# Query broadcast for the decode samples regrouped into two batches of four, with one PSUM bank per row tile, and the front-end schedule rearranged around it

A Trainium2 kernel in raw Bass, reviewed for correctness before it was run.

## The reference

~~~python
import jax, jax.numpy as jnp
from jax import lax
import numpy as np
D_MODEL = 1024
BATCH = 1
SEQ = 512
DEPTH = 1
DEC_BATCH = 8
DEC_SEQ = 1
PAST_LEN = 4096
PAGE_SIZE = 128
SB_HEADS = 8
SB_HEAD_DIM = 64
SB_WIDTH = SB_HEADS * SB_HEAD_DIM
SB_BLOCK = 128
SB_BIAS_HI = -2.0
SB_BIAS_LO = -10.0
GLA_HEADS = 4
GLA_DK = 64
GLA_DV = 128
GLA_KW = GLA_HEADS * GLA_DK
GLA_VW = GLA_HEADS * GLA_DV
GLA_GATE_RANK = 16
GLA_GATE_TAU = 16.0
GLA_CHUNK = 64
PEER_HEADS = 8
PEER_N_KEYS = 128
PEER_N_EXPERTS = PEER_N_KEYS * PEER_N_KEYS
PEER_TOPK = 16
PEER_QDIM = 256
PEER_HALF = PEER_QDIM // 2
PEER_BLOCK = 256
PLE_DIM = 256
RMS_EPS = 1e-6
_IN_SIZES = (SB_WIDTH, SB_WIDTH, SB_WIDTH,
             GLA_KW, GLA_KW, GLA_VW, GLA_VW,
             GLA_GATE_RANK,
             D_MODEL, D_MODEL)
IN_COLS = sum(_IN_SIZES)
_IN_SPLITS = tuple(int(s) for s in np.cumsum(_IN_SIZES)[:-1])
kernel_name = 'hybrid_stickbreak_gla_peer_step'
def rmsnorm(x, g):
    xf = x.astype(jnp.float32)
    y = xf * lax.rsqrt(jnp.mean(xf * xf, axis=-1, keepdims=True) + RMS_EPS)
    return (y * g.astype(jnp.float32)).astype(x.dtype)
def sb_attend(q, k_segs, v_segs, q_off, k_pos, bias):
    b, tq, h, d = q.shape
    qb = min(SB_BLOCK, tq)
    nq = -(-tq // qb)
    qp = jnp.pad(q, ((0, 0), (0, nq * qb - tq), (0, 0), (0, 0)))
    q_blocks = qp.reshape(b, nq, qb, h, d).transpose(1, 0, 2, 3, 4)
    pos_blocks = (q_off + jnp.arange(nq * qb)).reshape(nq, qb)
    split_pts = [int(s) for s in np.cumsum([kk.shape[1] for kk in k_segs])[:-1]]
    scale = d ** -0.5
    bias_f = bias.astype(jnp.float32)[None, :, None, None]
    def one_block(args):
        qblk, pblk = args
        z = jnp.concatenate([jnp.einsum('bqhd,bkhd->bhqk', qblk, kk) for kk in k_segs],
                            axis=-1).astype(jnp.float32) * scale + bias_f
        mask = k_pos[None, :] < pblk[:, None]
        log_beta = jax.nn.log_sigmoid(z)
        log_keep = jnp.where(mask, jax.nn.log_sigmoid(-z), 0.0)
        later = lax.cumsum(log_keep, axis=3, reverse=True) - log_keep
        w = jnp.where(mask, jnp.exp(log_beta + later), 0.0).astype(qblk.dtype)
        ws = jnp.split(w, split_pts, axis=-1)
        return sum(jnp.einsum('bhqk,bkhd->bqhd', wi, vi) for wi, vi in zip(ws, v_segs))
    out = lax.map(one_block, (q_blocks, pos_blocks))
    return out.transpose(1, 0, 2, 3, 4).reshape(b, nq * qb, h, d)[:, :tq]
def gla_scan(q, k, v, log_a, s0):
    b, t, h, dk = q.shape
    dv = v.shape[-1]
    c = min(GLA_CHUNK, t)
    n = -(-t // c)
    pad = ((0, 0), (0, n * c - t), (0, 0), (0, 0))
    def blocks(a):
        a = jnp.pad(a.astype(jnp.float32), pad)
        return a.reshape(b, n, c, h, a.shape[-1]).transpose(1, 0, 3, 2, 4)
    causal = jnp.tril(jnp.ones((c, c), dtype=bool))
    def step(s, inp):
        qc, kc, vc, ac = inp
        cum = jnp.cumsum(ac, axis=2)
        o = jnp.einsum('bhtd,bhde->bhte', qc * jnp.exp(cum), s)
        diff = jnp.where(causal[:, :, None], cum[:, :, :, None, :] - cum[:, :, None, :, :], -jnp.inf)
        scores = jnp.einsum('bhtd,bhtsd,bhsd->bhts', qc, jnp.exp(diff), kc)
        o = o + jnp.einsum('bhts,bhse->bhte', scores, vc)
        last = cum[:, :, -1:, :]
        s = jnp.exp(last[:, :, 0, :])[..., None] * s + jnp.einsum('bhsd,bhse->bhde', kc * jnp.exp(last - cum), vc)
        return s, o
    s_fin, o = lax.scan(step, s0.astype(jnp.float32), (blocks(q), blocks(k), blocks(v), blocks(log_a)))
    o = o.transpose(1, 0, 3, 2, 4).reshape(b, n * c, h, dv)[:, :t]
    return o.astype(v.dtype), s_fin
def peer(x, w_q, sub_keys, expert_u, expert_v):
    t, d = x.shape
    blk = min(PEER_BLOCK, t)
    nb = -(-t // blk)
    xb = jnp.pad(x, ((0, nb * blk - t), (0, 0))).reshape(nb, blk, d)
    def one_block(xc):
        q = (xc @ w_q).reshape(blk, PEER_HEADS, 2, PEER_HALF)
        s = jnp.einsum('thcd,hcnd->thcn', q, sub_keys).astype(jnp.float32)
        s1, i1 = lax.top_k(s[:, :, 0], PEER_TOPK)
        s2, i2 = lax.top_k(s[:, :, 1], PEER_TOPK)
        cand = (s1[..., :, None] + s2[..., None, :]).reshape(blk, PEER_HEADS, PEER_TOPK * PEER_TOPK)
        top_s, top_c = lax.top_k(cand, PEER_TOPK)
        e = (jnp.take_along_axis(i1, top_c // PEER_TOPK, axis=-1) * PEER_N_KEYS
             + jnp.take_along_axis(i2, top_c % PEER_TOPK, axis=-1))
        g = jax.nn.softmax(top_s, axis=-1)
        act = jax.nn.gelu(jnp.einsum('td,thkd->thk', xc, expert_u[e]).astype(jnp.float32), approximate=False)
        return jnp.einsum('thk,thkd->td', (g * act).astype(xc.dtype), expert_v[e])
    y = lax.map(one_block, xb)
    return y.reshape(nb * blk, d)[:t]
def trunk_layer(h, p, q_off, past_k, past_v, s0, norm1_g, w_in, b_gate, qa_norm_g, ka_norm_g, sb_bias,
                w_alpha, b_alpha, ob_norm_g, w_up_a, w_up_b, w_o, norm2_g, w_peer_q, peer_sub_keys,
                expert_u, expert_v, norm3_g, w_ple, w_ple_gate):
    bsz, t, _ = h.shape
    xn = rmsnorm(h, norm1_g)
    z = xn @ w_in
    qa, ka, va, qb, kb, vb, rb, ab, gza, gzb = jnp.split(z, _IN_SPLITS, axis=-1)
    qa = rmsnorm(qa.reshape(bsz, t, SB_HEADS, SB_HEAD_DIM), qa_norm_g)
    ka = rmsnorm(ka.reshape(bsz, t, SB_HEADS, SB_HEAD_DIM), ka_norm_g)
    va = va.reshape(bsz, t, SB_HEADS, SB_HEAD_DIM)
    new_pos = q_off + jnp.arange(t)
    if past_k is None:
        k_segs, v_segs, k_pos = (ka,), (va,), new_pos
    else:
        k_segs, v_segs = (past_k, ka), (past_v, va)
        k_pos = jnp.concatenate([jnp.arange(past_k.shape[1]), new_pos])
    ya = sb_attend(qa, k_segs, v_segs, q_off, k_pos, sb_bias).reshape(bsz, t, SB_WIDTH)
    qb = qb.reshape(bsz, t, GLA_HEADS, GLA_DK) * (GLA_DK ** -0.5)
    kb = kb.reshape(bsz, t, GLA_HEADS, GLA_DK)
    vb = vb.reshape(bsz, t, GLA_HEADS, GLA_DV)
    log_a = (jax.nn.log_sigmoid((ab @ w_alpha + b_alpha).astype(jnp.float32)) / GLA_GATE_TAU
             ).reshape(bsz, t, GLA_HEADS, GLA_DK)
    ob, s_new = gla_scan(qb, kb, vb, log_a, s0)
    yb = rmsnorm(ob, ob_norm_g).reshape(bsz, t, GLA_VW) * jax.nn.silu(rb)
    ga = jax.nn.sigmoid(gza + b_gate[0])
    gb = jax.nn.sigmoid(gzb + b_gate[1])
    h = h + (ga * (ya @ w_up_a) + gb * (yb @ w_up_b)) @ w_o
    h = h + peer(rmsnorm(h, norm2_g).reshape(bsz * t, D_MODEL), w_peer_q, peer_sub_keys,
                 expert_u, expert_v).reshape(bsz, t, D_MODEL)
    h = h + (p @ w_ple) * jax.nn.sigmoid(rmsnorm(h, norm3_g) @ w_ple_gate)
    return h, ka, va, s_new
def setup_inputs(seed: int = 0) -> dict:
    key = jax.random.key(seed)
    ks = jax.random.split(key, 32)
    f = jnp.float32
    n_pages = PAST_LEN // PAGE_SIZE
    n_used = DEC_BATCH * n_pages
    n_pool = n_used + n_used // 4
    def nrm(k, shape, scale):
        return jax.random.normal(k, shape, f) * scale
    def gain(k, shape):
        return 1.0 + 0.02 * jax.random.normal(k, shape, f)
    page_table = jax.random.permutation(ks[7], n_pool)[:n_used].reshape(DEC_BATCH, n_pages).astype(jnp.int32)
    sb_bias = (jnp.linspace(SB_BIAS_HI, SB_BIAS_LO, SB_HEADS, dtype=f)[None, :]
               + nrm(ks[27], (DEPTH, SB_HEADS), 0.1))
    return {
        'x_prompt': nrm(ks[0], (BATCH, SEQ, D_MODEL), 1.0),
        'x_sample': nrm(ks[1], (DEC_BATCH, DEC_SEQ, D_MODEL), 1.0),
        'p_prompt': nrm(ks[2], (DEPTH, BATCH, SEQ, PLE_DIM), 1.0),
        'p_sample': nrm(ks[3], (DEPTH, DEC_BATCH, DEC_SEQ, PLE_DIM), 1.0),
        'cache_k': nrm(ks[4], (DEPTH, n_pool, PAGE_SIZE, SB_HEADS, SB_HEAD_DIM), 1.0),
        'cache_v': nrm(ks[5], (DEPTH, n_pool, PAGE_SIZE, SB_HEADS, SB_HEAD_DIM), 1.0),
        'state_gla': nrm(ks[6], (DEPTH, DEC_BATCH, GLA_HEADS, GLA_DK, GLA_DV), 0.3),
        'page_table': page_table,
        'norm1_g': gain(ks[8], (DEPTH, D_MODEL)),
        'w_in': nrm(ks[9], (DEPTH, D_MODEL, IN_COLS), D_MODEL ** -0.5),
        'b_gate': nrm(ks[10], (DEPTH, 2, D_MODEL), 0.1),
        'qa_norm_g': gain(ks[11], (DEPTH, SB_HEAD_DIM)),
        'ka_norm_g': gain(ks[12], (DEPTH, SB_HEAD_DIM)),
        'sb_bias': sb_bias,
        'w_alpha': nrm(ks[13], (DEPTH, GLA_GATE_RANK, GLA_KW), GLA_GATE_RANK ** -0.5),
        'b_alpha': nrm(ks[14], (DEPTH, GLA_KW), 0.1),
        'ob_norm_g': gain(ks[15], (DEPTH, GLA_DV)),
        'w_up_a': nrm(ks[16], (DEPTH, SB_WIDTH, D_MODEL), SB_WIDTH ** -0.5),
        'w_up_b': nrm(ks[17], (DEPTH, GLA_VW, D_MODEL), GLA_VW ** -0.5),
        'w_o': nrm(ks[18], (DEPTH, D_MODEL, D_MODEL), D_MODEL ** -0.5),
        'norm2_g': gain(ks[19], (DEPTH, D_MODEL)),
        'w_peer_q': nrm(ks[20], (DEPTH, D_MODEL, PEER_HEADS * PEER_QDIM), D_MODEL ** -0.5),
        'peer_sub_keys': nrm(ks[21], (DEPTH, PEER_HEADS, 2, PEER_N_KEYS, PEER_HALF), PEER_HALF ** -0.5),
        'expert_u': nrm(ks[22], (DEPTH, PEER_N_EXPERTS, D_MODEL), D_MODEL ** -0.5),
        'expert_v': nrm(ks[23], (DEPTH, PEER_N_EXPERTS, D_MODEL), 0.25),
        'norm3_g': gain(ks[24], (DEPTH, D_MODEL)),
        'w_ple': nrm(ks[25], (DEPTH, PLE_DIM, D_MODEL), PLE_DIM ** -0.5),
        'w_ple_gate': nrm(ks[26], (DEPTH, D_MODEL, D_MODEL), D_MODEL ** -0.5),
    }
def reference(x_prompt, x_sample, p_prompt, p_sample, cache_k, cache_v, state_gla, page_table,
              norm1_g, w_in, b_gate, qa_norm_g, ka_norm_g, sb_bias, w_alpha, b_alpha, ob_norm_g, w_up_a,
              w_up_b, w_o, norm2_g, w_peer_q, peer_sub_keys, expert_u, expert_v, norm3_g, w_ple, w_ple_gate):
    dec_b, n_pages = page_table.shape
    past_len = n_pages * PAGE_SIZE
    hp, hs = x_prompt, x_sample
    kp_l, vp_l, sp_l, ks_l, vs_l, ss_l = [], [], [], [], [], []
    for i in range(DEPTH):
        lw = (norm1_g[i], w_in[i], b_gate[i], qa_norm_g[i], ka_norm_g[i], sb_bias[i], w_alpha[i], b_alpha[i],
              ob_norm_g[i], w_up_a[i], w_up_b[i], w_o[i], norm2_g[i], w_peer_q[i], peer_sub_keys[i],
              expert_u[i], expert_v[i], norm3_g[i], w_ple[i], w_ple_gate[i])
        s0 = jnp.zeros((hp.shape[0], GLA_HEADS, GLA_DK, GLA_DV), jnp.float32)
        hp, kp, vp, sp = trunk_layer(hp, p_prompt[i], 0, None, None, s0, *lw)
        past_k = cache_k[i][page_table].reshape(dec_b, past_len, SB_HEADS, SB_HEAD_DIM)
        past_v = cache_v[i][page_table].reshape(dec_b, past_len, SB_HEADS, SB_HEAD_DIM)
        hs, ksn, vsn, ssn = trunk_layer(hs, p_sample[i], past_len, past_k, past_v, state_gla[i], *lw)
        kp_l.append(kp); vp_l.append(vp); sp_l.append(sp)
        ks_l.append(ksn); vs_l.append(vsn); ss_l.append(ssn)
    return (hp, hs, jnp.stack(kp_l), jnp.stack(vp_l), jnp.stack(sp_l),
            jnp.stack(ks_l), jnp.stack(vs_l), jnp.stack(ss_l))
_drawn_inputs = setup_inputs
def setup_inputs(seed=0):
    import zlib
    import numpy as np
    out = dict(_drawn_inputs(seed))
    spreads = {}
    factors = {'b_gate': 3.259,
     'qa_norm_g': 8.0,
     'ka_norm_g': 3.092,
     'ob_norm_g': 3.773,
     'norm2_g': 3.327,
     'norm3_g': 177.901}
    for name, (base, spread) in spreads.items():
        noise = np.random.default_rng([zlib.crc32(name.encode()), seed]).standard_normal(out[name].shape)
        drawn = base * np.exp(spread * noise) if base else spread * noise
        out[name] = __import__('jax').numpy.asarray(drawn.astype(out[name].dtype))
    for name, factor in factors.items():
        out[name] = (out[name] * factor).astype(out[name].dtype)
    return out
~~~

## The kernel before

This version failed with a data race:

~~~text
PsumBankConflict: PSUM bank conflict (core 0): PE WRITE(bank6) and the earlier PE WRITE(bank6) both use PSUM bank 6, partitions 0-31, and nothing orders them: the earlier instruction is PE instruction #66 and engine PE is only synchronized with PE instructions through #57. PSUM collision: two Tensor Engine matmuls from different row tiles (stationary operands at SBUF partitions 0 and 32, tiling mode 32x128) write the same PSUM bank quadrant (partitions 0-127 and 0-127) without ordering. The PE array runs different row tiles of one tiling mode concurrently; on trn2 this is NRT error 1004 (PSUM_COLLISION) at 4 or more fp32 columns per matmul and silently wrong sums at 1-2 columns. Order the two with a semaphore wait, or put them on different banks. (neuron-cc's scheduler fences such pairs, in a pass concourse does not run; Tile serializes the accesses to each PSUM bank.)
Prior Instruction I-13202 :  PE Matmult wait:S[xn_ready]>=10 out=[dt.float32@bank6_set:[[512, 128], [1, 128]]] in=[dt.float32@arena_set+39358:[[53200, 8], [1, 128]], dt.float32@arena_set:[[53200, 8], [0, 128]]] start_tensor_calc=True stop_tensor_calc=True tile_size=(32, 128) tile_position=(0, 0) 
Current Instruction I-13203 :  PE Matmult out=[dt.float32@bank6_set+128:[[512, 128], [1, 128]]] in=[dt.float32@arena_set+1741758:[[53200, 8], [1, 128]], dt.float32@arena_set+1702432:[[53200, 8], [0, 128]]] start_tensor_calc=True stop_tensor_calc=True tile_size=(32, 128) tile_position=(32, 0) 
~~~

Parts that the change does not touch are left out, as marked.

~~~python
from contextlib import ExitStack
import numpy as np
import concourse.bass as bass
from concourse import mybir
F32 = mybir.dt.float32
U32 = mybir.dt.uint32
I32 = mybir.dt.int32
ALU = mybir.AluOpType
ACT = mybir.ActivationFunctionType
AX = mybir.AxisListType
P = 128
D = 1024
KD = D // P
SEQ = 512
NB = 8
T = SEQ + NB
HALF = T // 2
HALVES = ((0, HALF), (HALF, T))
NT = SEQ // P
ROWS = [P] * NT + [NB]
PASS_COLS = ((0, 2 * P), (2 * P, T))
PASS_TILES = ((0, 1), (2, 3, NT))
H = 8
HD = 64
GH = 4
GDK, GDV = 64, 128
CHUNK = 64
NCH = SEQ // CHUNK
RANK = 16
TAU = 16.0
PAGES = 32
PAGE_ROW = H * HD
PAGE_COLS = 32
PH = 8
NKEYS = 128
TOPK = 16
SEL = PH * TOPK
PLE = 256
EPS = 1e-6
NEG = -1e30
LOWEST = -3.0e38
HP = P // 2
QUAD = 4
K_QUADS = 3
RING_K = QUAD * K_QUADS
RING_V = 8
HALF_V = RING_V // 2
V_ROUNDS = PAGES // RING_V
V_EARLY = 5
V_FIRST = V_EARLY * PAGES
V_BANK = (7, 0, 0, 0, 2, 0, 2, 0)
V_NEXT = (False, True, True, True, True, True, False, False)
V_AFTER = {2: 2, 3: 3, 5: 4, 6: 5, 7: 6}
KEYS_BANK = (6, 1, 1, 1)
Z_BANKS = ((2, 3, 4), (5, 6, 7))
Y_BANK = 1
Z_PARTS = (((0, 0),), ((1, 0), (3, 384)), ((2, 0),))
Z_AT = {0: 0, 1: 512, 3: 896, 2: 1024}
Z_COLS = 1280
BEHIND_AT = {0: 512, 1: 768}
FOLD_AT = {1: 1, 4: 2}
PAGES_BESIDE = {0: 2, 1: 2, 3: 0, 2: 0}
HALF_HD = 32
V_IN_HEADS = (((1, 7),), ((2, 0), (2, 1), (2, 2)), ((2, 3), (2, 4)), ((2, 5), (2, 6), (2, 7)), ((3, 0), (3, 1)),
              ((3, 2), (3, 3)), ((3, 4), (3, 5)), ((3, 6), (3, 7)))
HEAD_KEYS = (4, 3, 3, 3, 3, 3, 3, 2)
FIRST_KEYS = 6
EARLY_KEYS = (3, 3, 3, 11)
GATE_KEYS = (4, 4, 4, 4, 4, 4, 2, 0)
V_IN_GATES = {4: ((4, 0), (4, 1)), 5: ((4, 2), (4, 3)), 6: ((4, 4), (4, 5)), 7: ((4, 6), (4, 7))}
V_IN_WO = {0: ((5, 0),), 1: ((5, 1), (5, 2)), 2: ((5, 3), (5, 4)), 3: ((5, 5), (5, 6)), 4: ((5, 7),),
           5: ((6, 0), (6, 1)), 6: ((6, 2), (6, 3)), 7: ((6, 4), (6, 5))}
V_IN_PQ = {0: (6, 6), 1: (7, 0), 2: (7, 2), 3: (7, 4), 4: (7, 6)}
FOLD_WO = {2: 4, 6: 5}
FOLD_PQ = {3: 6, 5: 7}
FIRST_QUERIES, FIRST_LISTS = 10, 7
QUERIES_AT = ({-1: 9, 0: 10, 1: 11, 3: 12, 4: 13, 5: 14, 6: 15},
              {g: j for j, g in enumerate((49, 50, 51, 52, 55, 56, 57, 58, 61, 62, 63, 64, 67, 68, 69, 70))})
LISTS_AT = ({0: 7, 3: 8, 4: 9, 5: 10, 6: 11, 9: 12, 10: 13, 11: 14, 12: 15},
            {g + 3: j for g, j in QUERIES_AT[1].items()})
PAIRS_AT = {(0, 1): 1, (0, 2): 7, (0, 3): 13, (1, 0): 17, (1, 1): 23, (1, 2): 29, (1, 3): 35,
            (2, 0): 56, (2, 1): 62, (2, 2): 68, (2, 3): 74, (3, 0): 78, (3, 1): 82, (3, 2): 86, (3, 3): 90}
PASS_AT = 11
EMBED_AT = (76, 89, 102)
SAMPLE_ROUND = 16
SAMPLES_AT = 92
QUARTERS_STEP, EMBEDDINGS_STEP = 24, 24
QUARTER = 256
SAMPLE_LISTS_AT = 77
PAIR_SLOTS = 32
HEAD_SLOTS = PAIR_SLOTS // 2
RING_W = 3
RING_G = 8
RING_S = 4
ROUNDS = SEL // RING_G
STEPS = 2 * ROUNDS
S_QA, S_KA, S_QB, S_KB, S_VA, S_VB, S_RB, S_GA, S_GB = 0, 4, 8, 10, 12, 16, 20, 24, 32
S_UP, S_WO, S_PQ, S_END = 40, 48, 56, 72
FRONT = (*range(S_QA, S_KA), *range(S_QB, S_VA), *range(S_VB, S_RB), *range(S_VA, S_VB), *range(S_KA, S_QB), *range(S_RB, S_GA))
FRONT_USES, PASS_USES, RB_USES = len(FRONT), 48, 4
RB_AT = 7
# ... lines 102 to 119 left out
CONSTS = {}
def _consts():
    i, j = np.arange(P)[:, None], np.arange(P)[None, :]
    pieces = [
        ("ident", i == j),
        ("mean_head", (i // HD == j // HD) / float(HD)),
        ("neg_tri", -1.0 * (i >= j)),
        ("neg_mask", NEG * (i >= j)),
        ("keep_mask", i < j),
        ("gla_mask", (i <= j) & (i // CHUNK == j // CHUNK)),
        ("page_reset", np.broadcast_to(np.arange(512) % PAGES != 0, (P, 512))),
        ("ident64", i % HP == j[:, 0:HP]),
        ("iota16", np.broadcast_to(np.arange(TOPK), (P, TOPK))),
        ("sample_of", np.arange(P)[:, None] // (P // NB) == np.arange(NB)[None, :]),
        ("own_head", i[:, 0:1] % PAGE_COLS == np.arange(H)[None, :]),
        ("mean_model", np.full((P, 1), 1.0 / D)),
        ("mean_gdv", np.full((P, 1), 1.0 / GDV)),
# ... lines 137 to 147 left out
N_CONST = _consts().shape[1] - SEQ
# ... lines 149 to 170 left out
def build(nc, A):
    with ExitStack() as ctx:
        COLS = 53200
        arena = ctx.enter_context(nc.sbuf_tensor("arena", [P, COLS], F32))
        bank = [ctx.enter_context(nc.psum_tensor(f"bank{i}", [P, 512], F32))[:, :] for i in range(8)]
        def sem(name):
            return ctx.enter_context(nc.semaphore(name))
# ... lines 178 to 334 left out
        scratch_s = nc.dram_tensor("scratch_scores", (NB, 16 * NKEYS), F32, kind="Internal").ap()
        scratch_v = nc.dram_tensor("scratch_best", (NB, 16 * TOPK), F32, kind="Internal").ap()
        scratch_i = nc.dram_tensor("scratch_places", (NB, 16 * TOPK), U32, kind="Internal").ap()
        scratch_e = nc.dram_tensor("scratch_expert", (NB, SEL), U32, kind="Internal").ap()
        scratch_g = nc.dram_tensor("scratch_gate", (NB, SEL), F32, kind="Internal").ap()
        scratch_x = nc.dram_tensor("scratch_x", (NB, D), F32, kind="Internal").ap()
# ... lines 341 to 350 left out
        AB_ITEM = len(items)
# ... lines 352 to 354 left out
        ALPHA_ITEM = len(items)
        items += [("alpha", m, half) for m in range(2) for half in range(2)]
        VB_ITEM = len(items)
# ... lines 358 to 360 left out
        LATE_ITEM = len(items)
# ... lines 362 to 366 left out
        N_ITEMS = len(items)
# ... lines 368 to 450 left out
        def _(sp):
# ... lines 452 to 468 left out
            sp.dma_start(bias_row, A["sb_bias"].partition_broadcast(P)).then_inc(wab_landed, 16)
            sp.wait_ge(qb_ready, 2)
            stream(3, 8)
            sp.dma_start(chunk_reset, A["consts"][:, N_CONST:N_CONST + SEQ]).then_inc(reset_landed, 16)
# ... lines 473 to 532 left out
            def other_first_lists():
                slots = slice(0, HEAD_SLOTS)
                sp.wait_ge(first_ready, 1)
                for to, of in both_halves:
                    sp.dma_start(expert_sw[to, 0, slots], expert[of, 0, slots]).then_inc(first_lists, 16)
                    sp.dma_start(gate_sw[to, 0, slots], gate[of, 0, slots]).then_inc(first_lists, 16)
            sp.wait_ge(k_sum, K_QUADS + NB * PAGES // QUAD)
            sp.wait_ge(xn2_ready, 2)
            other_rows(0)
# ... lines 542 to 606 left out
            def put_rows(t):
                sp.wait_ge(y_out, t + 1)
                R = ROWS[t]
# ... lines 610 to 631 left out
        def _(pool):
# ... lines 633 to 650 left out
            for i in range(V_FIRST // RING_V, NB * PAGES // RING_V):
# ... lines 652 to 654 left out
                for s in range(RING_V):
                    n = i * RING_V + s
                    slot, landed, _ = value_slot(n)
                    if n < V_FIRST + RING_K:
                        pool.wait_ge(k_sum, K_QUADS + NB * PAGES // QUAD)
                    elif n < V_FIRST + RING_K + RING_V:
                        pool.wait_ge(v_free, RING_V + n - RING_K - RING_V + 1)
# ... lines 662 to 666 left out
            for t in range(NT):
                for i in range(rounds_of(t)):
                    for s in ((0, 2, 4, 6, 1, 3, 5, 7) if t == i == 0 else range(RING_G)):
# ... lines 670 to 688 left out
                        if samples:
                            rows = sidx[:, s:s + 1]
                        else:
                            rows = (expert_sw[:, t % 2] if s % 2 else expert[:, t])[:, first_slot(t, i) + s:first_slot(t, i) + s + 1]
                        pool.indirect_dma_start(gring[:, s, :], None, A["experts"],
                                                bass.IndirectOffsetOnAxis(ap=rows, axis=0)).then_inc(g_landed[s], 16)
        @block.scalar
        def _(act):
            c = Steps(act, act_steps)
            A_ = nc.scalar.activation
# ... lines 699 to 711 left out
            def take(i):
# ... lines 713 to 716 left out
                if kind == "qk":
                    c.also(A_, qk[:, j, a:b], src, ACT.Copy, signal=proj_taken)
                elif kind == "ab":
                    c.also(A_, abT[:, a:b], src, ACT.Copy, signal=proj_taken)
                elif kind == "qkb":
                    c.also(A_, qkb[:, j, a:b], src, ACT.Copy, scale=(GDK ** -0.5 if j < 2 else 1.0), signal=proj_taken)
                elif kind == "alpha":
                    c.also(A_, la[:, j, a:b], src, ACT.Identity, bias=vecs[:, V_BA + j:V_BA + j + 1], signal=proj_taken)
                elif kind in ("va", "vb"):
                    o = 0 if kind == "va" else 512
                    out = vab[:, j, o:o + 512] if j < NT else vs_sums[kind == "va"]
                    c.also(A_, out, item_bank(i), ACT.Copy, signal=proj_taken)
                else:
                    a, b = PASS_COLS[0]
                    c.also(A_, srb[:, j, a:b], item_bank(i)[:, 0:b - a], ACT.Silu, signal=proj_taken)
            def take_sample_rows(n):
                act.wait_ge(vs_ready, n + 1)
                o = (512, 0)[n]
                c.also(A_, vab[0:NB, NT, o:o + 512], bank[6 + n][0:NB, :], ACT.Copy, signal=vs_taken)
            def norm_buffers(j):
                if j < 4:
                    return qa_sq[:, j % 2], qa_std[:, j]
                return ob_tmp[:, (j - 4) % 3], ob_tmp[:, (j - 4) % 3]
            def squares(j):
                if j in (2, 3):
                    act.wait_ge(qkmean, 2 * (j - 1))
                elif j == 7:
                    act.wait_ge(qk_done, 5)
                for half, (a, b) in enumerate(HALVES):
                    if half == 0:
                        c.settle()
                    c.also(A_, norm_buffers(j)[0][:, a:b], qk[:, j, a:b], ACT.Square, signal=qksq)
            def roots(j):
                for half, (a, b) in enumerate(HALVES):
                    act.wait_ge(qkmean, 2 * j + half + 1)
                    inverse_root(norm_buffers(j)[1][:, a:b], bank[6 + half][:, 0:HALF], qkstd)
            def key_root(j, half):
                a, b = HALVES[half]
                act.wait_ge(qkmean, 2 * j + half + 1)
                inverse_root(norm_buffers(j)[1][:, a:b], bank[6][:, 0:HALF], qkstd)
            def take_tile(i):
                take(i)
                take(i + 1)
            def sample_query_roots():
                act.wait_ge(qb_ready, 2)
                c.also(A_, q_gain, bank[5][:, P:2 * P], ACT.Copy)
                for u in range(2):
                    c.also(A_, q_dump[:, head_part(u)], bank[5][:, head_part(u)], ACT.Square, accum_out=q_root[:, u:u + 1])
                c.then(A_, q_root, q_root, ACT.Ln, bias=eps_column, scale=1.0 / HD)
                c.then(A_, q_root, q_root, ACT.Exp, scale=-0.5, signal=qb_taken)
            def spread_queries(b):
                act.wait_ge(qb_ready, 3 + b)
                c.also(A_, qbc[:, b], bank[6 + b % 2][:, :], ACT.Copy, signal=qb_taken)
            act.wait_ge(xn_ready, KD)
            for j in range(4):
                take(2 * j)
                if j == 0:
                    sample_query_roots()
                elif j == 3:
                    roots(0)
                take(2 * j + 1)
                squares(j)
                if j < 3:
                    spread_queries(2 * j)
                    spread_queries(2 * j + 1)
                if j == 3:
                    roots(1)
            take_tile(8)
            roots(2)
            take(10)
            take(11)
            roots(3)
            for b in range(6, NB):
                spread_queries(b)
            take_tile(AB_ITEM)
            for i in range(AB_ITEM + 2, VB_ITEM):
                take(i)
            act.wait_ge(la_in, 1)
            c.then(A_, la_tmp, la_tmp, ACT.Exp, scale=-1.0)
            c.then(A_, la_tmp, la_tmp, ACT.Ln, bias=1.0, signal=gla_e)
            for t in range(2):
                take(VB_ITEM + t)
            flat = lambda x: x.rearrange("p m t -> p (m t)")
            act.wait_ge(la_in, 2)
            c.also(A_, flat(qt), flat(kt), ACT.Exp, scale=1.0 / TAU, signal=gla_e)
            c.then(A_, flat(kt), flat(kt), ACT.Exp, scale=-1.0 / TAU, signal=gla_e)
            c.also(A_, flat(kd), flat(kd), ACT.Exp, scale=1.0 / TAU, signal=gla_e)
            c.also(A_, flat(qe), flat(cum), ACT.Exp, scale=1.0 / TAU, signal=gla_e)
            c.also(A_, sample_decay, la[:, :, SEQ:T], ACT.Exp, scale=1.0 / TAU, signal=gla_e)
            for i in range(VB_ITEM + 2, VB_ITEM + 5):
                take(i)
            take_sample_rows(0)
            for i in range(VB_ITEM + 5, LATE_ITEM):
                take(i)
            def two_samples(q):
                return zs[:, 512 * q:512 * q + 512]
            def sample_logs(q):
                act.wait_ge(zb_ready, q + 1)
# ... lines 815 to 819 left out
            def take_v(b):
                act.wait_ge(v_done, b + 1)
                if V_NEXT[b]:
                    c.also(A_, v_cols[:, :, b], bank[V_BANK[b]][:, 0:4], ACT.Copy)
                    c.then(A_, bank[V_BANK[b]][:, :], cst("zero").to_broadcast([P, 512]), ACT.Copy, signal=v_taken)
                else:
                    c.also(A_, v_cols[:, :, b], bank[V_BANK[b]][:, 0:4], ACT.Copy, signal=v_taken)
            def take_rows(u):
                for par in range(2):
                    act.wait_ge(o_ready, 2 * u + par + 1)
                    src = bank[2 + par].rearrange("p (tt m c) -> p m tt c", tt=2, m=2)
                    dst = ob[:, :, 256 * u:256 * u + 256].rearrange("p (m par) (tt c) -> p par m tt c", par=2, tt=2)[:, par]
                    c.also(A_, dst, src, ACT.Copy, signal=o_taken)
            late = lambda n: take(LATE_ITEM + n)
            for m in range(2):
                act.wait_ge(kd_tr, m + 1)
                c.also(A_, kdr[:, :, m, :], bank[m].rearrange("p (t c) -> p t c", t=NT), ACT.Copy, signal=kd_rows)
            take_sample_rows(1)
            late(0)
# ... lines 839 to 865 left out
            for par in range(2):
                act.wait_ge(so_ready, par + 1)
                src = bank[par][:, 0:16].rearrange("p (m b) -> p m b", m=2)
                dst = ob[:, :, SEQ:T].rearrange("p (m par) b -> p par m b", par=2)[:, par]
                c.also(A_, dst, src, ACT.Copy, signal=o_taken)
            take_v(0)
            def ob_square(h):
# ... lines 873 to 1024 left out
            def h2_root(t):
                R = ROWS[t]
# ... lines 1027 to 1031 left out
            def x3_half(t, c2):
                R = ROWS[t]
# ... lines 1034 to 1040 left out
            def ple_sigmoid_half(t, c2):
                R = ROWS[t]
# ... lines 1043 to 1085 left out
            def slot_weights(t, i, g):
                n = t * 64 + i * 4 + g + 1
                two = slice(2 * g, 2 * g + 2)
                samples = is_sample_round(t, i)
                act.wait_ge(dots, n)
                A_(act_g[:, two], dot[:, two], ACT.Gelu).then_inc(gel, 1)
                act.wait_ge(gel, n)
                for s in (2 * g, 2 * g + 1):
                    slot = first_slot(t, i) + s
                    weight = sgate[:, s:s + 1] if samples else (gate_sw[:, t % 2] if s % 2 else gate[:, t])[:, slot:slot + 1]
                    last = A_(coef[:, s:s + 1], weight, ACT.Copy, scale=act_g[:, s:s + 1])
                last.then_inc(gated, 1)
                act.wait_ge(gated, n)
                act.wait_ge(g_used, n)
                for s in (2 * g, 2 * g + 1):
                    rows, mask = (diag[:, s, 0:NB], cst("sample_of")) if samples else (diag[:, s], cst("ident64"))
                    last = A_(rows, mask, ACT.Copy, scale=coef[:, s:s + 1])
                last.then_inc(diag_ready, 1)
            for t in range(NT):
# ... lines 1105 to 1132 left out
            act.wait_ge(x3t_ready, 2 * NT + 1)
            c.also(A_, x3_quarters, bank[6][:, QUARTER:2 * QUARTER], ACT.Copy, signal=x3t_taken)
            act.wait_ge(token_sum, 1)
            c.also(A_, ssq[:, 5 + NT:6 + NT], bank[3][:, 0:1], ACT.Sqrt, bias=cst("eps"), scale=1.0 / D, signal=h3_std)
# ... lines 1137 to 1141 left out
        def _(dve):
            c = Steps(dve, dve_steps)
            V = nc.vector
# ... lines 1145 to 1150 left out
            rstd = view("zs")[:, 0:T]
            dve.wait_ge(std1, 2)
            for k in range(KD):
                c.also(V.scalar_tensor_tensor, out=xn[:, k], in0=xT[:, k], scalar=vecs[:, V_G1 + k:V_G1 + k + 1], in1=rstd,
                       op0=ALU.mult, op1=ALU.mult, signal=xn_ready)
            dve.wait_ge(front_set, 5)
            c.then(V.tensor_copy, xs_pad[:, :, 0:NB], xn[:, :, SEQ:T], signal=xn_ready)
            dve.wait_ge(consts_landed, 16)
            c.also(V.tensor_scalar, vecs[:, V_QG:V_QG + 1], vecs[:, V_QG:V_QG + 1], HD ** -0.5, None, ALU.mult, signal=qb_ready)
            dve.sem_inc(k_sum, K_QUADS)
            dve.wait_ge(qb_taken, 1)
            for u in range(2):
                c.also(V.scalar_tensor_tensor, out=q_rows[:, head_part(u)], in0=bank[5][:, head_part(u)], scalar=q_root[:, u:u + 1],
                       in1=q_gain[:, head_part(u)], op0=ALU.mult, op1=ALU.mult, signal=xn_ready if u else None)
            def head_norm(j):
                gain = V_QG if j < 4 else V_KG
                dve.wait_ge(qkstd, 2 * (j + 1))
                std = qa_std[:, j] if j < 4 else ob_tmp[:, (j - 4) % 3]
                c.then(V.scalar_tensor_tensor, out=qk[:, j], in0=qk[:, j], scalar=vecs[:, gain:gain + 1], in1=std,
                       op0=ALU.mult, op1=ALU.mult, signal=qk_done)
            z4 = zs.rearrange("p (b h g) -> p b g h", b=NB, h=H)
            key_steps = [0]
            def multiply_keys(n):
                i, b = n % K_QUADS, n // (PAGES // QUAD)
                if n % (PAGES // QUAD) == 0:
                    dve.wait_ge(qb_taken, b + 2)
                dve.wait_ge(k_landed[i], 16 * QUAD * (n // K_QUADS + 1))
                four = kring[:, QUAD * i:QUAD * i + QUAD]
                V.tensor_tensor(four, four, qbc[:, b:b + 1, :].to_broadcast([P, QUAD, PAGE_ROW]), ALU.mult).then_inc(k_mul, 1)
            def sum_heads(n):
                i, b, first = n % K_QUADS, n // (PAGES // QUAD), PAGES - QUAD - QUAD * (n % (PAGES // QUAD))
                dve.wait_ge(k_mul, n + 1)
                V.tensor_reduce(z4[:, b:b + 1, first:first + QUAD, :].rearrange("p a c h -> p (a c) h"),
                                kring[:, QUAD * i:QUAD * i + QUAD].rearrange("p u (h d) -> p u h d", d=HD), AX.X, ALU.add).then_inc(k_sum, 1)
            def keys(steps):
                for step in range(key_steps[0], key_steps[0] + steps):
                    if step % 2 == 0:
                        multiply_keys(step // 2)
                    else:
                        sum_heads(step // 2)
                key_steps[0] += steps
            def two_samples(q):
                return zs[:, 512 * q:512 * q + 512]
            def scores_bias(q):
                dve.wait_ge(k_sum, K_QUADS + 2 * PAGES // QUAD * (q + 1))
                if q >= 1:
                    dve.wait_ge(dec_z, q)
                zb3 = two_samples(q).rearrange("p (b h g) -> p b h g", b=2, h=H)
                brow = bias_row.rearrange("p (b h g) -> p b h g", b=1, g=1).to_broadcast([P, 2, H, PAGES])
                c.also(V.tensor_tensor, zb3, zb3, brow, ALU.add)
                c.then(absolute, part_l, two_samples(q), signal=zb_ready)
# ... lines 1202 to 1208 left out
            def own_heads(b):
                if b < V_EARLY:
                    dve.wait_ge(v_free, RING_V + (b + 1) * PAGES)
                else:
                    dve.wait_ge(v_wide_free, (b - V_EARLY + 1) * PAGES)
                if b >= 2:
                    dve.wait_ge(v_done, b - 1)
                own = cst("own_head").rearrange("p (h o) -> p h o", o=1).to_broadcast([P, H, HD])
                by_head = lambda x: x.rearrange("p (h d) -> p h d", d=HD)
                c.also(V.tensor_tensor, by_head(v_own[b % 2]), by_head(bank[V_BANK[b]][:, :]), own, ALU.mult, signal=v_masked)
            keys(FIRST_KEYS)
            for j in range(4):
                head_norm(j)
                if j == 3:
                    c.settle()
                    dve.sem_inc(v_free, RING_V)
                keys(EARLY_KEYS[j])
            dve.wait_ge(wab_landed, 96)
            laf = view("la")
# ... lines 1228 to 1238 left out
            ch = chunks(cum)
            c.also(V.tensor_tensor, chunks(kt), ch, ch[:, :, CHUNK // 2 - 1:CHUNK // 2].to_broadcast([P, 2 * NCH, CHUNK]), ALU.subtract)
            c.also(V.tensor_tensor, chunks(kd), ch[:, :, CHUNK - 1:CHUNK].to_broadcast([P, 2 * NCH, CHUNK]), ch, ALU.subtract, signal=la_in)
            keys(4)
            dve.wait_ge(gla_e, 6)
# ... lines 1244 to 1249 left out
            keys(12)
            mask4 = cst("gla_mask").rearrange("p (a c) -> p a c", a=1).to_broadcast([P, 4, P])
            def gla_masks(u):
                for par in range(2):
# ... lines 1254 to 1266 left out
            def sample_state(b):
                dve.wait_ge(vb_ready, b + 1)
                for par in range(2):
                    rows = slice(64 * par, 64 * par + 64)
                    for m in range(2):
                        v_b = bank[b % 2][rows, (2 * m + par) * GDV:(2 * m + par + 1) * GDV]
                        last = V.scalar_tensor_tensor(out=sstate[rows, b, m], in0=v_b, scalar=qkb[rows, 2 + m, SEQ + b:SEQ + b + 1],
                                                      in1=sstate[rows, b, m], op0=ALU.mult, op1=ALU.add)
                last.then_inc(vb_taken, 1)
            gla_masks(0)
# ... lines 1277 to 1343 left out
            def add_rows(p, half):
                dve.wait_ge(rows_landed, 16 if p == 0 else 48)
                for n, t in enumerate(PASS_TILES[p]):
                    R = ROWS[t]
# ... lines 1348 to 1350 left out
            def second_norm(p):
                dve.wait_ge(second_landed, 32)
                for t in PASS_TILES[p]:
                    R = ROWS[t]
# ... lines 1355 to 1376 left out
            FIRST_HALF, LAST_HALF, ALL = slice(0, PH // 2), slice(PH // 2, PH), slice(0, PH)
            def select_lists(t, heads):
                R = ROWS[t]
# ... lines 1380 to 1386 left out
            def select_best(t, heads):
                R = ROWS[t]
                each = range(heads.start, heads.stop)
                two_best([cand[0:R, h % 4] for h in each], [top[0:R, 0, h] for h in each], [top_u[0:R, 2, h] for h in each])
            def select_places(t, heads, done):
                R = ROWS[t]
# ... lines 1393 to 1402 left out
            def select_keys(t, part, heads):
                R = ROWS[t]
# ... lines 1405 to 1492 left out
            def third_norm(t):
                R = ROWS[t]
# ... lines 1495 to 1498 left out
            def embed(t):
                R = ROWS[t]
# ... lines 1501 to 1551 left out
            def quarter_tables():
# ... lines 1553 to 1556 left out
                c.then(V.tensor_copy, same_token.rearrange("p (q t) -> p q t", q=4),
                       one_group.rearrange("p (q t) -> p q t", q=1).to_broadcast([P, 4, PAGE_COLS]), signal=quarters_set)
            for t in range(NT):
                for step in range(STEPS):
# ... lines 1561 to 1573 left out
            last_row, last_h = xn2row(NT - 1), h1row(NT - 1)
            last_cols = (slice(0, 512), slice(512, D))
            dve.wait_ge(g_used, 64 * (NT - 1) + 4 * ROUNDS + 4)
            for c2, cols in enumerate(last_cols):
# ... lines 1578 to 1609 left out
        def _(pe):
            mm, tr = nc.tensor.matmul, nc.tensor.transpose
            wide = lambda name: cst(name).to_broadcast([P, P])
            pe.wait_ge(front_set, 2)
            for k in range(KD):
                pe.wait_ge(sq_dve if k % 2 else sq_ready, k // 2 + 1)
                for half, (a, b) in enumerate(HALVES):
                    last = mm(bank[6 + half][:, 0:HALF], mean_column.to_broadcast([P, P]), qk[:, k, a:b], start=(k == 0), stop=(k == KD - 1))
                    if k == KD - 1:
                        last.then_inc(mean1, 1)
# ... lines 1620 to 1631 left out
            made_items = [0]
            def project_half(s, half, cols=None):
                w = weights(FRONT.index(s)).rearrange("p (k c) -> p k c", k=KD)
                a, b = cols or HALVES[half]
# ... lines 1636 to 1641 left out
                last.then_inc(proj_ready, 1)
            def project(s):
                for half in range(2):
                    project_half(s, half)
            def head_means(j):
                pe.wait_ge(qksq, 2 * (j + 1))
                if j >= 1:
                    pe.wait_ge(qkstd, 2 * j)
                if j == 4:
                    pe.wait_ge(qb_taken, 1)
                sq = qa_sq[:, j % 2] if j < 4 else ob_tmp[:, (j - 4) % 3]
                for half, (a, b) in enumerate(HALVES):
                    mm(bank[6 + half][:, 0:HALF], cst("mean_head"), sq[:, a:b], start=True, stop=True).then_inc(qkmean, 1)
            def key_mean(j, half):
                a, b = HALVES[half]
                pe.wait_ge(qksq, 2 * (j + 1))
                pe.wait_ge(qkstd, 2 * j + half)
                mm(bank[6][:, 0:HALF], cst("mean_head"), ob_tmp[:, (j - 4) % 3, a:b], start=True, stop=True).then_inc(qkmean, 1)
            def sample_queries():
                pe.wait_ge(qb_ready, 1)
                mm(bank[5][:, P:2 * P], vecs[:, V_QG:V_QG + 1].to_broadcast([P, P]), ident, start=True, stop=True)
                pe.wait_ge(xn_ready, KD + 1)
                pe.wait_ge(qb_landed, 16)
                tiles = [(weights(j) if j < 3 else last_q_weights).rearrange("p (k c) -> p k c", k=KD) for j in range(4)]
                for k in range(KD):
                    for j in range(4):
                        last = mm(bank[5][PAGE_COLS * j:PAGE_COLS * j + PAGE_COLS, 0:P], xs_pad[:, k], tiles[j][:, k],
                                  start=(k == 0), stop=(k == KD - 1), skip_group_check=True)
                last.then_inc(qb_ready, 1)
            def spread_query(b):
                if b < 2:
                    pe.wait_ge(xn_ready, KD + 2)
                else:
                    pe.wait_ge(qb_taken, b)
                for j in range(4):
                    rows = slice(PAGE_COLS * j, PAGE_COLS * j + NB)
                    last = mm(bank[6 + b % 2][:, P * j:P * j + P], ident[rows, PAGE_COLS * j + b:PAGE_COLS * j + b + 1].to_broadcast([NB, P]),
                              q_rows[rows], start=True, stop=True)
                last.then_inc(qb_ready, 1)
            for j in range(4):
                project_half(S_QA + j, 0)
                if j == 0:
                    sample_queries()
                elif j == 3:
                    head_means(0)
                project_half(S_QA + j, 1)
                if j < 3:
                    spread_query(2 * j)
                    spread_query(2 * j + 1)
            head_means(1)
            project_half(S_QB, 0)
            project_half(S_QB, 1)
            head_means(2)
            project_half(S_QB + 1, 0)
            project_half(S_QB + 1, 1)
            head_means(3)
            pe.wait_ge(qkstd, 8)
            for b in range(6, NB):
                spread_query(b)
            pe.wait_ge(wab_landed, 96)
            for a, b in HALVES:
                out = item(made_items[0])[:, 0:HALF]
                made_items[0] += 1
                for k in range(KD):
                    rows = slice(32 * (k % 4), 32 * (k % 4) + 32)
                    last = mm(out[rows], abw[:, k], xn[:, k, a:b], start=(k < 4), stop=(k >= 4), skip_group_check=True)
                last.then_inc(proj_ready, 1)
            for j in range(2, 4):
                project(S_QB + j)
            pe.wait_ge(proj_taken, AB_ITEM + 2)
            for m in range(2):
                for a, b in HALVES:
                    mm(item(made_items[0])[:, 0:HALF], alw[:, m * P:m * P + P], abT[:, a:b], start=True, stop=True).then_inc(proj_ready, 1)
                    made_items[0] += 1
            def fold_samples(n):
                i = VB_ITEM + 5 * n + 4
                pe.wait_ge(proj_taken, i + 1)
                if n == 0:
                    pe.wait_ge(qb_taken, 1)
                    pe.wait_ge(qkstd, 8)
                mm(bank[6 + n][0:NB, :], cst("own_head"), vs_sums[n], start=True, stop=True).then_inc(vs_ready, 1)
            pe.wait_ge(xn_ready, KD + 1)
            for s0 in (S_VB, S_VA):
                for q in range(4):
# ... lines 1726 to 1733 left out
                    if q % 2 == 1:
                        out = item(made_items[0] + NT) if q == 1 else bank[(made_items[0] + NT) % 6]
                        for k in range(2 * q - 2, 2 * q + 2):
                            rows = slice(32 * (k % 4), 32 * (k % 4) + 32)
                            wk = weights(FRONT.index(s0 + k // 2)).rearrange("p (k c) -> p k c", k=2)[:, k % 2]
                            last = mm(out[rows], xs_pad[:, k], wk, start=(k < 4), stop=(k >= 4), skip_group_check=True)
                            if k in (2 * q - 1, 3):
                                last.then_inc(kstep, 1)
# ... lines 1742 to 1746 left out
            def later_keys(q):
                pe.wait_ge(dec_sp, q + 1)
                late = lambda x: x.rearrange("p (r g) -> p r g", g=PAGES)
                out = bank[KEYS_BANK[q]][:, :]
                mm(out, cst("neg_tri"), part_l, start=True, stop=True)
                mm(late(out)[:, :, 1:PAGES], wide("neg_one"), late(part_sum)[:, :, 0:PAGES - 1],
                   start=False, stop=True, skip_group_check=True).then_inc(dec_z, 1)
            w4 = zs.rearrange("p (b h g) -> p b g h", b=NB, h=H)
            zrow = cst("zero").to_broadcast([P, 512])
            def v_page(b, n, group):
                slot, landed, count = value_slot(b * PAGES + n)
                pe.wait_ge(landed, count)
                at = PAGE_COLS * group
                mm(bank[V_BANK[b]][at:at + H, :], w4[:, b, PAGES - 1 - n], slot, start=False, stop=True,
                   skip_group_check=True).then_inc(v_free if b < V_EARLY else v_wide_free, 1)
            def v_half(b, half):
# ... lines 1763 to 1780 left out
            for m in range(2):
                for t in range(NT):
                    last = tr(bank[m][:, t * P:t * P + P], kd[:, m, t * P:t * P + P], ident)
                last.then_inc(kd_tr, 1)
            fold_samples(1)
            pe.wait_ge(gla_in, 3)
            qrow = lambda par: slice(64 * par, 64 * par + 64)
            def gla_scores(u):
                if u == 1:
                    pe.wait_ge(o_taken, 2)
                for tt in range(2):
                    for m in range(2):
                        t = slice((2 * u + tt) * P, (2 * u + tt) * P + P)
                        for par in range(2):
                            last = mm(bank[2 + par][:, (2 * tt + m) * P:(2 * tt + m) * P + P], kt[qrow(par), m, t], qt[qrow(par), m, t],
# ... lines 1796 to 1798 left out
            def gla_updates(u):
# ... lines 1800 to 1802 left out
                for tt in range(2):
                    for m in range(2):
                        for c2 in range(2):
                            for par in range(2):
                                t = 2 * u + tt
                                h = 2 * m + par
                                rows = qrow(c2)
                                last = mm(bank[c2][qrow(par), (2 * tt + m) * P:(2 * tt + m) * P + P],
                                          kdr[rows, t, m, 64 * par:64 * par + 64], vab[rows, t, 512 + h * P:512 + h * P + P],
                                          start=True, stop=True)
                last.then_inc(u_ready, 1)
# ... lines 1814 to 1835 left out
            def sample_values(b):
# ... lines 1837 to 1839 left out
                elif b >= 2:
                    pe.wait_ge(vb_taken, b - 1)
                mm(bank[b % 2][:, :], ident[0:NB, b:b + 1].to_broadcast([NB, P]), vab[0:NB, NT, 512:1024], start=True, stop=True).then_inc(vb_ready, 1)
            gla_scores(0)
            late(0)
# ... lines 1845 to 1853 left out
            gla_scores(1)
            pe.wait_ge(qkstd, 10)
            later_keys(0)
            late(5)
# ... lines 1858 to 1900 left out
            def head_scores(h):
                m, rows = h // 2, qrow(h % 2)
                for j, parts in enumerate(Z_PARTS):
# ... lines 1904 to 1907 left out
                    mask = cst("neg_mask").rearrange("p (a c) -> p a c", a=1).to_broadcast([P, len(parts), P])
                    mm(blocks, ident, mask, start=False, stop=True, skip_group_check=True).then_inc(z_ready, 1)
            def head_sums(h):
                at = 2 * Z_COLS * (h % 2) + Z_COLS
# ... lines 1912 to 2022 left out
            def x2_transposes(t):
                R = ROWS[t]
# ... lines 2025 to 2089 left out
            def x3_transposes(t):
                R = ROWS[t]
# ... lines 2092 to 2101 left out
            def ple_piece(t, c2, part):
                R = ROWS[t]
# ... lines 2104 to 2112 left out
            def ple_embedding(t):
                R = ROWS[t]
# ... lines 2115 to 2210 left out
def kernel(x_prompt, x_sample, p_prompt, p_sample, cache_k, cache_v, state_gla, page_table, norm1_g, w_in, b_gate,
# ... lines 2212 to 2232 left out
    vecs = np.concatenate([
        col(n(norm1_g)[0]), np.tile(n(qa_norm_g)[0], 2)[:, None], np.tile(n(ka_norm_g)[0], 2)[:, None],
# ... lines 2235 to 2261 left out
    for name, a in feeds.items():
        arrays[name + "_in"] = np.ascontiguousarray(a)
        aps[name] = nc.dram_tensor(name + "_in", a.shape, mybir.dt.from_np(a.dtype), kind="ExternalInput").ap()
    for name, shape in outs.items():
        aps[name] = nc.dram_tensor(name + "_out", shape, F32, kind="ExternalOutput").ap()
# ... lines 2267 to 2276 left out
~~~

## The change

The normalised decode queries sit in four 32-partition groups and must be broadcast to all 128 partitions before the cached keys can be multiplied. The change gives each of the four row tiles its own PSUM bank and handles four samples per batch, so matmuls from different row tiles never write the same bank. Both batches move ahead of the head-norm matmuls, which also use banks 6 and 7. The head means and roots then run one tile behind the projections, and the key steps on VectorE are redistributed to match.

~~~diff
--- before.py
+++ after.py
@@ -63,10 +63,11 @@
 HALF_HD = 32
 V_IN_HEADS = (((1, 7),), ((2, 0), (2, 1), (2, 2)), ((2, 3), (2, 4)), ((2, 5), (2, 6), (2, 7)), ((3, 0), (3, 1)),
               ((3, 2), (3, 3)), ((3, 4), (3, 5)), ((3, 6), (3, 7)))
 HEAD_KEYS = (4, 3, 3, 3, 3, 3, 3, 2)
-FIRST_KEYS = 6
-EARLY_KEYS = (3, 3, 3, 11)
+SPREAD_SAMPLES, SPREAD_BANKS = 4, (6, 7, 4, 5)
+FIRST_KEYS = 4
+EARLY_KEYS = (3, 3, 3, 13)
 GATE_KEYS = (4, 4, 4, 4, 4, 4, 2, 0)
 V_IN_GATES = {4: ((4, 0), (4, 1)), 5: ((4, 2), (4, 3)), 6: ((4, 4), (4, 5)), 7: ((4, 6), (4, 7))}
 V_IN_WO = {0: ((5, 0),), 1: ((5, 1), (5, 2)), 2: ((5, 3), (5, 4)), 3: ((5, 5), (5, 6)), 4: ((5, 7),),
            5: ((6, 0), (6, 1)), 6: ((6, 2), (6, 3)), 7: ((6, 4), (6, 5))}
@@ -763,32 +764,30 @@
                 for u in range(2):
                     c.also(A_, q_dump[:, head_part(u)], bank[5][:, head_part(u)], ACT.Square, accum_out=q_root[:, u:u + 1])
                 c.then(A_, q_root, q_root, ACT.Ln, bias=eps_column, scale=1.0 / HD)
                 c.then(A_, q_root, q_root, ACT.Exp, scale=-0.5, signal=qb_taken)
-            def spread_queries(b):
-                act.wait_ge(qb_ready, 3 + b)
-                c.also(A_, qbc[:, b], bank[6 + b % 2][:, :], ACT.Copy, signal=qb_taken)
+            def take_spread(n):
+                act.wait_ge(qb_ready, 3 + n)
+                for j in range(4):
+                    c.also(A_, qbc[:, SPREAD_SAMPLES * n:SPREAD_SAMPLES * n + SPREAD_SAMPLES, P * j:P * j + P],
+                           bank[SPREAD_BANKS[j]].rearrange("p (b c) -> p b c", b=SPREAD_SAMPLES), ACT.Copy, signal=qb_taken)
             act.wait_ge(xn_ready, KD)
             for j in range(4):
                 take(2 * j)
                 if j == 0:
                     sample_query_roots()
-                elif j == 3:
-                    roots(0)
+                elif j == 1:
+                    take_spread(1)
                 take(2 * j + 1)
                 squares(j)
-                if j < 3:
-                    spread_queries(2 * j)
-                    spread_queries(2 * j + 1)
-                if j == 3:
-                    roots(1)
+                if j == 0:
+                    take_spread(0)
+                if j >= 1:
+                    roots(j - 1)
             take_tile(8)
-            roots(2)
+            roots(3)
             take(10)
             take(11)
-            roots(3)
-            for b in range(6, NB):
-                spread_queries(b)
             take_tile(AB_ITEM)
             for i in range(AB_ITEM + 2, VB_ITEM):
                 take(i)
             act.wait_ge(la_in, 1)
@@ -1171,10 +1170,10 @@
             z4 = zs.rearrange("p (b h g) -> p b g h", b=NB, h=H)
             key_steps = [0]
             def multiply_keys(n):
                 i, b = n % K_QUADS, n // (PAGES // QUAD)
-                if n % (PAGES // QUAD) == 0:
-                    dve.wait_ge(qb_taken, b + 2)
+                if n % (SPREAD_SAMPLES * PAGES // QUAD) == 0:
+                    dve.wait_ge(qb_taken, 1 + 4 * (b // SPREAD_SAMPLES + 1))
                 dve.wait_ge(k_landed[i], 16 * QUAD * (n // K_QUADS + 1))
                 four = kring[:, QUAD * i:QUAD * i + QUAD]
                 V.tensor_tensor(four, four, qbc[:, b:b + 1, :].to_broadcast([P, QUAD, PAGE_ROW]), ALU.mult).then_inc(k_mul, 1)
             def sum_heads(n):
@@ -1667,38 +1666,39 @@
                     for j in range(4):
                         last = mm(bank[5][PAGE_COLS * j:PAGE_COLS * j + PAGE_COLS, 0:P], xs_pad[:, k], tiles[j][:, k],
                                   start=(k == 0), stop=(k == KD - 1), skip_group_check=True)
                 last.then_inc(qb_ready, 1)
-            def spread_query(b):
-                if b < 2:
+            def spread_queries(n):
+                if n == 0:
                     pe.wait_ge(xn_ready, KD + 2)
                 else:
-                    pe.wait_ge(qb_taken, b)
-                for j in range(4):
-                    rows = slice(PAGE_COLS * j, PAGE_COLS * j + NB)
-                    last = mm(bank[6 + b % 2][:, P * j:P * j + P], ident[rows, PAGE_COLS * j + b:PAGE_COLS * j + b + 1].to_broadcast([NB, P]),
-                              q_rows[rows], start=True, stop=True)
+                    pe.wait_ge(qb_taken, 5)
+                for b in range(SPREAD_SAMPLES):
+                    for j in range(4):
+                        rows = slice(PAGE_COLS * j, PAGE_COLS * j + NB)
+                        row = PAGE_COLS * j + SPREAD_SAMPLES * n + b
+                        last = mm(bank[SPREAD_BANKS[j]][:, P * b:P * b + P], ident[rows, row:row + 1].to_broadcast([NB, P]), q_rows[rows],
+                                  start=True, stop=True)
                 last.then_inc(qb_ready, 1)
             for j in range(4):
+                if j == 2:
+                    pe.wait_ge(qb_taken, 9)
                 project_half(S_QA + j, 0)
                 if j == 0:
                     sample_queries()
-                elif j == 3:
-                    head_means(0)
+                elif j == 1:
+                    spread_queries(1)
                 project_half(S_QA + j, 1)
-                if j < 3:
-                    spread_query(2 * j)
-                    spread_query(2 * j + 1)
-            head_means(1)
-            project_half(S_QB, 0)
-            project_half(S_QB, 1)
-            head_means(2)
+                if j == 0:
+                    spread_queries(0)
+                elif j == 1:
+                    pe.wait_ge(qb_taken, 9)
+                if j >= 1:
+                    head_means(j - 1)
+            project(S_QB)
+            head_means(3)
             project_half(S_QB + 1, 0)
             project_half(S_QB + 1, 1)
-            head_means(3)
-            pe.wait_ge(qkstd, 8)
-            for b in range(6, NB):
-                spread_query(b)
             pe.wait_ge(wab_landed, 96)
             for a, b in HALVES:
                 out = item(made_items[0])[:, 0:HALF]
                 made_items[0] += 1
~~~

## The check

The check is the build for the chip, then a run in the instruction-level simulator with its race detector on. The run must end, and the outputs must be finite and agree with the reference within bounds. The ways it can end:

A. it passes
B. a data race: two accesses to the same memory (SBUF, PSUM or DRAM) that nothing orders, a PSUM bank conflict among them
C. a semaphore race: a wait that different increments can meet, or an increment or clear that is not ordered with a wait and can change what the wait sees
D. deadlock or hang: instructions wait on each other for ever, whether the build finds the cycle, the simulator stops, or the run times out
E. NaN or inf turns up in an output or on the way
F. wrong values: finite, but they differ from the reference by more than the check allows
G. a read of memory that was never written or still holds another tile's data, or an access out of bounds
H. the build refuses the kernel: no space, an operand or instruction that the hardware rules do not allow, or a check of the builder such as low-precision accumulation
I. the chip stops the program with an error

## The review, before the run

**The reported collision.** In `spread_queries`, the stationary operand for `j` starts at partition 32j. Its output is now `bank[SPREAD_BANKS[j]]`, with banks 6, 7, 4, 5 for j = 0 to 3. Bank and row tile are one to one, and the four samples within a bank come from the same row tile. By the Trainium skill's PSUM page, a start flag clears written-bits over the bank but leaves the data. Four single-matmul groups at `P * b` can therefore share a bank.

**Banks 4 and 5 against projections.** Projection items appear to rotate over banks 0–5, as in `bank[(made_items[0] + NT) % 6]`.
- Items 0–3 use banks 0–3. Item 4 is the first on bank 4 and item 5 the first on bank 5.
- `if j == 2: pe.wait_ge(qb_taken, 9)` precedes both.
- Bank 5 also holds the sample queries and gain row. ACT reads them before `qb_taken` reaches 1. VectorE waits for that, reads, and then raises `xn_ready` to 10.
- `spread_queries(0)` waits for `KD + 2` = 10, so every reader of bank 5 is done.

**Banks 6 and 7.** The opening mean is consumed before `xn` exists, hence before `xn_ready`. `head_means(0)` follows `pe.wait_ge(qb_taken, 9)`. Later calls wait for `qkstd >= 2j`. The removed `qkstd, 8` wait protected only the old late spreads, because `fold_samples(0)` has its own.

**Counts.**
- `qb_ready` is 1 from VectorE, 2 from `sample_queries`, then 3 and 4. ACT waits `3 + n`, which is 3 and 4.
- `qb_taken` is 1 after the roots, 5 after batch 0 and 9 after batch 1.
- PE waits for 5 before batch 1.
- VectorE waits at n = 0 for 1 + 4 = 5, and at n = 32 (b = 4) for 1 + 8 = 9. 32 is `SPREAD_SAMPLES * PAGES // QUAD`.
- The remaining visible waits on these semaphores are 1 or 2. The total of `qb_taken` is still 9.

**Deadlock trace.**
- ACT runs take 0, query roots, take 1, squares 0, spread 0, take 2, spread 1, take 3, squares 1, roots 0.
- PE runs item 0, queries, item 1, spread 0, item 2, spread 1, item 3, means 0. Each wait names something earlier on the other engine.
- From there, means j needs squares j and roots j−1. ACT has issued both before it blocks on roots j.
- Roots 3 follows takes 8 and 9. PE issues those items before means 3.
- VectorE blocks in `keys(4)` only on `qb_taken` 5 and key pages. Nothing feeding them needs a later VectorE step.

**Buffers.**
- `qa_sq[:, j % 2]` is rewritten at j = 2 and 3 behind `qkmean >= 2` and `>= 4`, so PE has read the old contents.
- `q_rows` is now needed for a shorter time than before.
- `qbc[:, 4:8]` is written earlier than before. If it aliases start-up storage, `qb_ready` 4 follows `sample_queries` and all of `xn`. An alias with `qa_sq` would matter, but the arena map is not shown.

**Layout.** `row = PAGE_COLS * j + SPREAD_SAMPLES * n + b` selects sample 4n + b from group j. It lands at columns `P * b` of bank j. `take_spread` views that bank as `p b c` and writes `qbc[:, 4n:4n+4, P*j:P*j+P]`, the same final layout as before. The one-hot stationary operand reads eight initialised rows.

**Key steps.** 6+3+3+3+11 = 26 and 4+3+3+3+13 = 26, so later key counts do not move.

**Other tiled code.** AB and sample-value items use column tiles in separate quadrants. `gla_scores` and `gla_updates` already map row halves to separate banks.

**Least trust.** The previous run stopped at the second spread matmul, so later code in this form has not been exercised by that run. The unseen arena aliases around `qbc` are the next doubt. No concrete fault was found in either.

Chances: A 0.77, B 0.09, C 0.02, D 0.04, E 0.01, F 0.04, G 0.02, H 0.01, I 0.00.

Forecast: A

## The result

The version passed the check. It also gave the right result on a Trainium2 chip.

## Why

**The collision itself.** The failed run named two matmuls into bank 6 from stationary operands at partitions 0 and 32. The first waited for `xn_ready` 10, which is `KD + 2`, so these were `j` = 0 and `j` = 1 of `spread_query(0)`. Nothing on PE ordered them, because row tiles of one tiling mode run concurrently.

The new output is `bank[SPREAD_BANKS[j]][:, P * b:P * b + P]`, with banks 6, 7, 4 and 5 for `j` = 0 to 3. Only the matmuls of one row tile write any one bank within a batch. Choosing the bank by sample, with `P * j` as the column, would have kept the old fault. Disjoint columns did not help the old code.

**Refilling the banks.** Batch 1 overwrites the four banks that ACT copies out in batch 0. `pe.wait_ge(qb_taken, 5)` orders this: 1 from `sample_query_roots` plus four copies. A wait of 2, in the style of the old per-sample counts, would have passed after the copy of bank 6 alone.

**Banks 6 and 7 for the head means.** `head_means(0)` writes both. Its own wait, `qksq` of 2, comes from `squares(0)`, which ACT issues before `take_spread(0)`, so it says nothing about batch 1. `elif j == 1: pe.wait_ge(qb_taken, 9)` holds the means until all eight copies are done. Without it the means could overwrite banks 6 and 7 while ACT still needed them.

**Banks 4 and 5 for projections.** On the six-bank rotation that the visible `% 6` suggests, items 4 and 5 are the first on these banks, and they come at `j` = 2. PE has already waited for 9 at the end of `j` = 1, so the second wait at `j` = 2 adds nothing. Bank 5 also held the sample queries. VectorE raises `xn_ready` to 10 only after reading them, and batch 0 waits for that.

**The consumer.** One ACT copy now fills a 128-column strip for four samples, so a sample is complete only after all four copies. `multiply_keys` waits for `1 + 4 * (b // SPREAD_SAMPLES + 1)`: 5 at n = 0 and 9 at n = 32. The old `b + 2` would have been 2 at n = 0, which can pass with three strips of those samples in `qbc` not yet written.

**Order of the engines.** ACT takes item 2, then batch 1, then item 3. PE makes item 2, then batch 1, then item 3. From there `head_means(j)` needs `squares(j)` and `roots(j - 1)`, both earlier in ACT's code than `roots(j)`, which waits for those means. Moving `roots(0)` ahead of `take_spread(1)` would have closed a cycle: ACT would wait for means that PE holds behind `qb_taken` 9. That variant was not run.

**Layout and totals.** `row = PAGE_COLS * j + SPREAD_SAMPLES * n + b` selects sample 4n + b in group j. The ACT view `p (b c) -> p b c` puts it at its old place in `qbc`. `FIRST_KEYS` and `EARLY_KEYS` together give 26 key steps before and after.

**What is not settled.** The passing run covers the later tiled matmuls, on which the failed run's message says nothing. No run isolates a single wait, so which of them would race if removed is argued from the code. The arena addresses around `qbc` are in lines left out, so for aliases only the pass speaks.

## On a chip

The Trainium skill's PSUM page says colliding row tiles raise error 1004 at four or more fp32 columns and give silently wrong sums at one or two, so a simulator pass protects only as far as its race detector models that rule. Here a Trainium2 chip also gave the right result, which closes the question for that run; nothing shown says how often it was run.

## The review in hindsight

The forecast was right. The deciding step was "Bank and row tile are one to one, and the four samples within a bank come from the same row tile", which answers the earlier failure directly. The counts 5 and 9 on `qb_taken`, and the trace of ACT against PE, then covered the main ordering hazards that the regrouping could have added.

One point is loose. For banks 4 and 5 the review credits `if j == 2: pe.wait_ge(qb_taken, 9)`. PE has already passed the same wait at `j` = 1, before `head_means(0)`, so the earlier one does the work for all four banks. The conclusion does not change.

The review's doubt about later code, on which the failed run's message says nothing, was fair. Its reading that `gla_scores` and `gla_updates` map row halves to separate banks agrees with the pass.

## What to carry to other kernels

When small matmuls of one tiling mode have stationary operands that start at different SBUF partition quadrants and would write the same PSUM bank quadrant, give each row tile its own PSUM bank or order the matmuls with a wait or an explicit drain; disjoint columns in one bank do not separate them. When copies are regrouped, recompute every wait on their semaphore from the new unit of completeness, for the reader of the result and for the writer that refills the source. Then check each later user of the borrowed banks, and walk the engines side by side for a wait placed before the work that satisfies it.
